# A change to a kernel

A Trainium2 kernel in Tile. Each change is traced through the code before it is run; then its result is given, and at the end why.

## The inputs

From the reference program:

~~~python
D_MODEL = 1024
BATCH = 1
SEQ = 512
DEPTH = 2
CHUNK = 64
Q_BLOCK = 128
MEM_LEN = 256
N_MIXERS = 2
ROPE_THETA = 500000.0
LN_EPS = 1e-5
DEEPNORM_ALPHA = (2.0 * DEPTH) ** 0.25
DEEPNORM_BETA = (8.0 * DEPTH) ** -0.25
DIFF_HEADS = 8
DIFF_HEAD_DIM = 64
DIFF_ROPE_DIM = DIFF_HEAD_DIM // 4
MLA_HEADS = 8
MLA_Q_RANK = 256
MLA_KV_RANK = 256
MLA_ROPE_DIM = 32
MLA_NOPE_DIM = 96
MLA_V_DIM = 128
IDX_HEADS = 16
IDX_DIM = 64
IDX_ROPE_DIM = IDX_DIM // 4
IDX_TOPK_MAX = 256
MEM_HEADS = 4
MEM_HEAD_DIM = D_MODEL // MEM_HEADS
N_GROUPS = 4
EXPERTS_PER_GROUP = 4
N_EXPERTS = N_GROUPS * EXPERTS_PER_GROUP
EXPERT_TOP_K = 2
EXPERT_FF = 512
N_DIFF_LAYERS = (DEPTH + 1) // 2
N_DSA_LAYERS = DEPTH // 2
kernel_name = "hybrid_diff_dsa_hmoe_deepnorm_encoder"
~~~

The reference program's inputs, by name, type and shape:

~~~text
x: float32 [1, 512, 1024]
mem: float32 [1, 256, 1024]
positions: int32 [1, 512]
a_w_in: float32 [1, 1024, 3072]
a_lambda: float32 [1, 4, 64]
a_subln_g: float32 [1, 128]
a_w_out: float32 [1, 1024, 1024]
b_w_in: float32 [1, 1024, 624]
b_q_norm_g: float32 [1, 256]
b_kv_norm_g: float32 [1, 256]
b_w_uq: float32 [1, 256, 1024]
b_w_qidx: float32 [1, 256, 1024]
b_w_uk: float32 [1, 8, 256, 96]
b_w_uv: float32 [1, 8, 256, 128]
b_w_out: float32 [1, 1024, 1024]
mem_w_kv: float32 [1024, 2048]
xa_w_q: float32 [2, 1024, 1024]
xa_w_out: float32 [2, 1024, 1024]
moe_w_group: float32 [2, 1024, 4]
moe_b_group: float32 [2, 4]
moe_w_expert: float32 [2, 1024, 16]
moe_b_expert: float32 [2, 16]
moe_w_gate: float32 [2, 16, 1024, 512]
moe_w_up: float32 [2, 16, 1024, 512]
moe_w_down: float32 [2, 16, 512, 1024]
ln_g: float32 [2, 3, 1024]
ln_b: float32 [2, 3, 1024]
~~~

## The kernel

This version passes the check below. Parts that the changes do not touch are left out, as marked.

~~~python
import math
import re
from contextlib import ExitStack
import numpy as np
import concourse.bass as bass
import concourse.tile as tile
from concourse import mybir
from concourse._compat import with_exitstack
from concourse.masks import make_identity
F32 = mybir.dt.float32
F32R = mybir.dt.float32r
F16 = mybir.dt.float16
BF16 = mybir.dt.bfloat16
I32 = mybir.dt.int32
AF = mybir.ActivationFunctionType
ALU = mybir.AluOpType
AX = mybir.AxisListType
ENG = mybir.EngineType
P = 128
D = 1024
S = 512
NT = S // P
MEM = 256
NE = 16
CHUNK = 64
EPS = 1e-5
ALPHA = (2.0 * 2) ** 0.25
NEG = -1.0e30
TOPK = 128
CAP = 128
NONE = 600
BIG = 4096.0
NX = 6
S0 = 2
DBL = (5, 11)
HP = 400
FILL = [["q2"], ["v1", "q3"], ["q4"], ["v2", "q5"], ["m0", "q6"], ["v3", "q7"], ["m1", "m2"], ["m3"]]
NFIRST = 3
RING = 7
EX = 8
XN = 57
DSA0 = ("P0", "P1", "F0 P2", "F1 P3")
DSA = ("F2 q0 F3 q1 s0 s1 q2 s2 q3 s3 u0 u1 u2 u3 "
       "k0 k1 k2 k3 k4 k5 k6 k7 v0 v1 v2 v3 x1 a0 x2 a1 x3 a2 a3")
LNS = 768
TG = 2
TLNS = 1024
TMAN = {mybir.EngineType.DVE}
SCT = 4
WB = 6
RB = 3
TWO_PI = 2.0 * math.pi
# ... lines 53 to 55 left out
RMAGIC = 1.5 * 2.0 ** 23
PI_IN = 3.1415925
IF_ENG = [ENG.PE, ENG.DVE, ENG.Activation, ENG.Pool, ENG.SP]
@with_exitstack
def encoder(ctx: ExitStack, tc: tile.TileContext, I, out):
    nc = tc.nc
    const = ctx.enter_context(tc.tile_pool(name="const", bufs=1))
    sb = ctx.enter_context(tc.tile_pool(name="sb", bufs=2))
    ps = ctx.enter_context(tc.tile_pool(name="ps", bufs=2, space=bass.MemoryType.PSUM))
    dr = ctx.enter_context(tc.tile_pool(name="dr", bufs=1, space=bass.MemoryType.DRAM))
    def mm(name):
        return ps.tile([P, 512], F32, tag="mm", name=name, bufs=2)
    def tp(name):
        return ps.tile([P, 512], F32, tag="tp", name=name, bufs=2)
    def sc2(name):
        return ps.tile([P, 1024], F32, tag="sc", name=name, bufs=2)
    BUFS = dict(a=3, b=2, c=2, d=2, e=2, f=2, g=2)
    def t4(tag, name, shape=None, dtype=F32):
        return sb.tile(shape or [P, 1024], dtype, tag=tag, name=name, bufs=BUFS[tag])
    def t2(tag, name, shape=None, dtype=F32):
        return sb.tile(shape or [P, 512], dtype, tag=tag, name=name, bufs=BUFS[tag])
    def act8(name, shape, dtype=F32R):
        return sb.tile(shape, dtype, tag="act", name=name, bufs=8)
    def w8(name, shape, dtype=F32R):
        return sb.tile(shape, dtype, tag="W", name=name, bufs=WB)
    def r8(name, shape):
        return sb.tile(shape, F32, tag="R", name=name, bufs=RB)
    class Tall:
        def __init__(self, name, dtype=F32R):
            self.t = [act8(f"{name}{q}", [P, 4, S], dtype) for q in range(2)]
        def __call__(self, k, c=slice(0, S)):
            return self.t[k // 4][:, k % 4, c]
    def small(name, shape, dtype=F32, bufs=2):
        return sb.tile(shape, dtype, tag="_" + re.sub(r"\d+", "", name), name=name, bufs=bufs)
    ctx.enter_context(tc.manual_schedule(engines={ENG.SP, ENG.Pool}))
    ident = const.tile([P, P], F32, name="ident")
    make_identity(nc, ident)
    junk = const.tile([P, 1024], BF16, name="junk")
    iota = sb.tile([P, P], F32, tag="e", name="iotaw", bufs=BUFS["e"])
    nc.gpsimd.iota(iota, pattern=[[1, P]], base=0, channel_multiplier=0, allow_small_or_imprecise_dtypes=True)
    iota16 = const.tile([P, P], F16, name="iota16")
    nc.vector.tensor_copy(iota16, iota)
    pidx = const.tile([P, 1], F32, name="pidx")
    nc.gpsimd.iota(pidx, pattern=[[0, 1]], base=0, channel_multiplier=1, allow_small_or_imprecise_dtypes=True)
    tokm = const.tile([P, NT], F16, name="tokm")
    tokf = const.tile([P, NT], F32, name="tokf")
# ... lines 102 to 104 left out
    tokp = const.tile([P, NT, 3], F32, name="tokp")
# ... lines 106 to 109 left out
    iotab = const.tile([P, P], F32, name="iotab")
    nc.vector.tensor_scalar(iotab, iota, BIG, None, op0=ALU.add)
    tri = const.tile([P, P], BF16, name="tri")
    nc.vector.tensor_scalar(tri, iota, pidx, None, op0=ALU.is_gt)
    iota_w = iota
    iota = const.tile([P, NE], F32, name="iota")
    nc.vector.tensor_copy(iota, iota_w[:, 0:NE])
    ones_b = const.tile([P, P], BF16, name="ones_b")
    nc.vector.memset(ones_b, 1.0)
    mrow = const.tile([1, P], BF16, name="mrow")
    nc.vector.memset(mrow[:, 0:CHUNK], NEG)
    nc.vector.memset(mrow[:, CHUNK:P], 0.0)
    mcol = const.tile([1, P], BF16, name="mcol")
    nc.vector.memset(mcol[:, 0:CHUNK], 0.0)
    nc.vector.memset(mcol[:, CHUNK:P], 1.0)
    posi = const.tile([P, NT], I32, name="posi")
    nc.gpsimd.dma_start(posi, I["positions"].rearrange("o (t p) -> p (o t)", p=P))
    CS = const.tile([P, NT, 32], F32, name="CS")
    SN = const.tile([P, NT, 32], F32, name="SN")
    CSD = const.tile([P, NT, 16], F32, name="CSD")
    SND = const.tile([P, NT, 16], F32, name="SND")
    def rope_tables():
        fr = const.tile([P, 16], F32, name="fr")
# ... lines 133 to 135 left out
        posf = const.tile([P, NT], F32, name="posf")
# ... lines 137 to 157 left out
    def rsqrt(x, n, name, mul, add):
# ... lines 159 to 173 left out
        return y
    def wsplit(raw, hi, lo, scale=None, chunks=1):
        if scale is None:
            n = raw.shape[1] // chunks
            for c in (slice(j * n, j * n + n) for j in range(chunks)):
                nc.scalar.activation(hi[:, c], raw[:, c], AF.Copy)
                nc.vector.tensor_tensor(lo[:, c], raw[:, c], hi[:, c].bitcast(F32), op=ALU.subtract)
        else:
            for k in range(raw.shape[1]):
                nc.scalar.activation(hi[:, k], raw[:, k], AF.Copy, scale=scale(k))
                nc.vector.scalar_tensor_tensor(lo[:, k], raw[:, k], scale(k), hi[:, k].bitcast(F32),
                                               op0=ALU.mult, op1=ALU.subtract)
        return hi, lo
    class Stream:
        def __init__(self):
            self.units, self.raw, self.n = [], {}, 0
        def add(self, name, src, shape=(P, 8, 256), scale=None, alloc=w8, depth=RB):
            loads = src if callable(src) else (lambda raw: [(raw, src)])
            self.units.append((name, loads, list(shape), scale, alloc, depth))
        def ahead(self, depth, q=nc.sync):
            for m in range(self.n, min(self.n + depth, len(self.units))):
                if m not in self.raw:
                    nm, loads, shape, _, alloc, _ = self.units[m]
                    self.raw[m] = r8(f"{nm}r", shape)
                    for sl, src in loads(self.raw[m]):
                        q.dma_start(sl, src)
        def get(self, name, chunks=1):
            n = self.n
            nm, _, shape, scale, alloc, depth = self.units[n]
            assert nm == name, (nm, name)
            self.ahead(1)
            W = wsplit(self.raw[n], alloc(name + "h", shape), alloc(name + "l", shape), scale, chunks)
            self.n += 1
            self.ahead(depth)
            return W
    U = Stream()
    def ts(t):
        return slice(t * P, (t + 1) * P)
    def mm3(o, terms):
        n = len(terms)
        for i, (lh, ll, rh, rl) in enumerate(terms):
            nc.tensor.matmul(o, lh, rh, start=i == 0, stop=False)
            nc.tensor.matmul(o, lh, rl, start=False, stop=False)
            nc.tensor.matmul(o, ll, rh, start=False, stop=i == n - 1)
    def split_evac(hi, lo, src):
        nc.scalar.activation(hi, src, AF.Copy)
        nc.vector.tensor_sub(lo, src, hi.bitcast(F32))
    def to_T(src, hT, t, name, halves=False):
        if halves:
            pts = [mm(f"{name}{q}") for q in range(2)]
# ... lines 224 to 237 left out
    def rope(dst, src, cs, sn, n, half, name):
        c = cs.unsqueeze(1).to_broadcast([P, n, 2 * half])
        t1 = small("rpa", [P, n, 2 * half], bufs=1)
        t2 = small("rpb", [P, n, 2 * half], bufs=1)
        nc.vector.tensor_tensor(t1, src, c, op=ALU.mult)
        nc.vector.tensor_tensor(t2[:, :, 0:half], src[:, :, half:],
                                sn[:, 0:half].unsqueeze(1).to_broadcast([P, n, half]), op=ALU.mult)
        nc.vector.tensor_tensor(t2[:, :, half:], src[:, :, 0:half],
                                sn[:, half:].unsqueeze(1).to_broadcast([P, n, half]), op=ALU.mult)
        nc.vector.tensor_tensor(dst, t1, t2, op=ALU.add)
    def load_gb(i, j, q=nc.gpsimd):
        g = t4("a", f"g{i}{j}")
        q.dma_start(g, I["ln_g"][i, j].partition_broadcast(P))
        b = t4("a", f"b{i}{j}")
        q.dma_start(b, I["ln_b"][i, j].partition_broadcast(P))
        return g, b
    def ln_stats(hx, sums, name, eps=EPS):
        nmu = small(name + "m", [P, 1])
        if len(sums) == 2:
            nc.vector.tensor_scalar(nmu, sums[0], sums[1], -1.0 / D, op0=ALU.add, op1=ALU.mult)
        else:
            nc.vector.tensor_scalar(nmu, sums[0], -1.0 / D, None, op0=ALU.mult)
        ss = small(name + "s", [P, 1])
        nc.scalar.activation(junk, hx, AF.Square, bias=nmu, accum_out=ss)
        return nmu, rsqrt(ss, 1, name, 1.0 / D, eps)
    def ln_scale(hx, nmu, gb):
        nc.vector.scalar_tensor_tensor(hx, hx, nmu, gb[0], op0=ALU.add, op1=ALU.mult)
    last_shift = [None]
    def ln_shift(hx, rstd, gb, n=LNS):
        c = slice(0, n)
        last = nc.vector.scalar_tensor_tensor(hx[:, c], hx[:, c], rstd, gb[1][:, c], op0=ALU.mult, op1=ALU.add)
        if n < D:
            c = slice(n, D)
            nc.gpsimd.tensor_scalar(hx[:, c], hx[:, c], rstd, None, op0=ALU.mult)
            nc.gpsimd.tensor_tensor(hx[:, c], hx[:, c], gb[1][:, c], op=ALU.add)
        last_shift[0] = last
    def out_proj(oT, src, ij, name, after, R=None, pre=None):
# ... lines 275 to 277 left out
        for hf in range(2):
            W = [U.get(f"{name}w{hf}{q}") for q in range(2)]
# ... lines 280 to 299 left out
    def reload(src, name, tags="abcd", q=nc.gpsimd, t0=0):
        hx = []
        for t, tag in enumerate(tags, t0):
            x = t4(tag, f"{name}{t}")
            q.dma_start(x, src[ts(t), :])
            hx.append(x)
        return hx
    def diff_attention(x_ap):
        w_in = I["a_w_in"][0]
        hT = (Tall("xTh"), Tall("xTl"))
# ... lines 310 to 325 left out
        nlam = const.tile([P, 1], F32, name="nlam")
# ... lines 327 to 333 left out
        def qk_proj(h):
            W = U.get(f"wqk{h}") if h else W0
# ... lines 336 to 368 left out
        def v_proj(g):
            W = U.get(f"wv{g}")
            vs[g] = t4("b", f"V{g}", [P, NT, 256])
            for th in range(2):
                pv = mm(f"pv{g}{th}")
                for u in range(2):
                    c = ts(2 * th + u)
                    mm3(pv[:, u * 256:(u + 1) * 256],
                        [(hT[0](k, c), hT[1](k, c), W[0][:, k, :], W[1][:, k, :]) for k in range(8)])
                nc.any.tensor_copy(vs[g][:, 2 * th:2 * th + 2, :], pv.rearrange("p (u n) -> p u n", u=2))
        def attend(h):
            V = vs[h // 2][:, :, ts(h % 2)]
            Q, K = qkT[h][:, 0], qkT[h][:, 1]
# ... lines 382 to 434 left out
    mk_d = dr.tile([4, P, 2, MEM], F32, name="mk_d")
    mv_d = dr.tile([4, P, 2, MEM], F32, name="mv_d")
    memT = []
    def mem_T():
        mh = w8("memTh", [P, 8, MEM])
        ml = w8("memTl", [P, 8, MEM])
        for u in range(2):
            mt = t4("d", f"mem{u}")
            nc.sync.dma_start(mt, I["mem"][0, u * P:(u + 1) * P, :])
            pt = sc2(f"mT{u}")
            for k in range(8):
                nc.tensor.transpose(pt[:, k * P:(k + 1) * P], mt[:, k * P:(k + 1) * P], ident)
            v = pt.rearrange("p (k n) -> p k n", k=8)
            split_evac(mh[:, :, ts(u)], ml[:, :, ts(u)], v)
        memT.extend([mh, ml])
    def mem_kv(h):
# ... lines 451 to 453 left out
        W = U.get(f"mwk{h}")
# ... lines 455 to 462 left out
        W = U.get(f"mwv{h}")
# ... lines 464 to 471 left out
    def mem_attention(i, hT):
        oT = (Tall(f"xoTh{i}"), Tall(f"xoTl{i}"))
        Qs = {}
        def q_proj(h):
            nm = f"{i}{h}"
            W = U.get(f"xwq{nm}")
            Q = Qs[h] = t4("a", f"xQ{nm}", [P, 2, S])
            o = [mm(f"xq{nm}{dt}") for dt in range(2)]
            for hf in range(2):
                c = slice(hf * 256, hf * 256 + 256)
                for dt in range(2):
                    mm3(o[dt][:, c], [(W[0][:, k, ts(dt)], W[1][:, k, ts(dt)], hT[0](k, c), hT[1](k, c))
                                      for k in range(8)])
            for dt in range(2):
                nc.any.tensor_copy(Q[:, dt, :], o[dt])
        def attend(h):
            nm = f"{i}{h}"
            Q = Qs[h]
# ... lines 490 to 528 left out
    h_d = dr.tile([S, D], F32, name="h_d")
    acc_d = dr.tile([S, D], F32, name="acc_d")
# ... lines 531 to 554 left out
        pt = tp(f"hTf{nm}")
# ... lines 556 to 569 left out
    def router_logits(R, t, stats):
        lg, rc = R["lg"][:, t, :], R["c"]
        nc.vector.scalar_tensor_tensor(lg, rc[:, 0:20], stats[0], lg, op0=ALU.mult, op1=ALU.add)
        nc.vector.tensor_tensor(lg, lg, R["lp"][:, 0:20], op=ALU.add)
        nc.vector.scalar_tensor_tensor(lg, lg, stats[1], rc[:, 20:40], op0=ALU.mult, op1=ALU.add)
    def router(i, R):
        lg = R["lg"]
        V = nc.vector
        n_ = [0]
        def T(shape, dtype=F32):
            n_[0] += 1
            if shape[1:] == [NT, NE] and dtype == F32:
                return sb.tile(shape, dtype, tag="rt", name=f"rt{i}_{n_[0]}", bufs=12)
            return sb.tile(shape, dtype, tag=f"rt{n_[0]}", name=f"rt{i}_{n_[0]}", bufs=1)
        def bc(x, n):
            return x.unsqueeze(2).to_broadcast([P, NT, n])
        def first(val, mx, n):
            m = T([P, NT, n])
            V.tensor_tensor(m, val, bc(mx, n), op=ALU.is_lt)
            V.scalar_tensor_tensor(m, m, 1000.0, iota[:, 0:n].unsqueeze(1).to_broadcast([P, NT, n]),
                                   op0=ALU.mult, op1=ALU.add)
            ix = T([P, NT])
            V.tensor_reduce(ix, m, axis=AX.X, op=ALU.min)
            oh = T([P, NT, n])
            V.tensor_tensor(oh, iota[:, 0:n].unsqueeze(1).to_broadcast([P, NT, n]), bc(ix, n), op=ALU.is_equal)
            return ix, oh
# ... lines 596 to 600 left out
        _, gsel = first(g, gm, 4)
# ... lines 602 to 614 left out
        sel = T([P, NT, 16])
        V.tensor_tensor(sel, oh1, oh2, op=ALU.add)
# ... lines 617 to 627 left out
        V.scalar_tensor_tensor(posm, pre, BIG, sel, op0=ALU.add, op1=ALU.mult)
# ... lines 629 to 707 left out
        V.tensor_reduce(xs, xm, axis=AX.X, op=ALU.add)
        V.tensor_scalar(xs, xs, float(NE - 1), None, op0=ALU.min)
        ex = T([P, NE])
        V.tensor_tensor(ex, exc, srv, op=ALU.subtract)
# ... lines 712 to 720 left out
    def expert_units(i, e):
        def w(nm):
            a = I["moe_w_" + nm][i]
            return a[e] if isinstance(e, int) else a[bass.ds(e, 1)].rearrange("o a b -> (o a) b")
        us = []
        for nm in ("gate", "up"):
            for kh in range(2):
                us.append((w(nm)[kh * 512:(kh + 1) * 512, :].rearrange("(k p) f -> p k f", p=P), [P, 4, 512]))
        for q in range(2):
            us.append((w("down")[q * 256:(q + 1) * 256, :].rearrange("(k p) f -> p k f", p=P), [P, 2, 1024]))
        return us
    last_ix = [None]
    def slot_tokens(pos, nm):
        o = tp(f"pi{nm}")
        for t in range(NT):
            oh = sb.tile([P, P], F16, tag="oh", name=f"oh{nm}{t}", bufs=2)
            nc.vector.tensor_scalar(oh, iota16, pos[:, t:t + 1], None, op0=ALU.is_equal)
            nc.tensor.matmul(o[:, 0:1], oh, tokm[:, t:t + 1], start=t == 0, stop=t == NT - 1)
        idx = small(f"ix{nm}", [P, 1], I32)
        last_ix[0] = nc.vector.tensor_scalar(idx, o[:, 0:1], float(NONE), None, op0=ALU.add)
        return idx
    def slot_rows(who, cv, e, base, nm):
        pw = small(f"pw{nm}", [P, NT, 8], bufs=3)
        pv = small(f"pv{nm}", [P, NT, 8], bufs=2)
        pb = small(f"pb{nm}", [P, NT, 6], BF16, bufs=3)
        for k, o in enumerate((pw, pv)):
            nc.vector.scalar_tensor_tensor(o, who[k].unsqueeze(2).to_broadcast([P, NT, 8]), e, cv[k],
                                           op0=ALU.is_equal, op1=ALU.mult)
# ... lines 749 to 751 left out
        for t in range(NT):
            oh.append(sb.tile([P, P], BF16, tag="ohf", name=f"oh{nm}{t}", bufs=4))
# ... lines 754 to 757 left out
        return pw, pb, oh
    def slot_sums(rows, nm):
        o = tp(f"pi{nm}")
        for t in range(NT):
            nc.tensor.matmul(o[:, 0:6], rows[2][t], rows[1][:, t, :], start=t == 0, stop=t == NT - 1)
        return o
    def slot_out(rows, o, nm):
        sw = small(f"sw{nm}", [P, 2], bufs=8)
        nc.vector.tensor_reduce(sw, o[:, 0:6].rearrange("p (a b) -> p a b", a=2), axis=AX.X, op=ALU.add)
        idx = small(f"sx{nm}", [P, 1], I32, bufs=8)
        nc.vector.tensor_scalar(idx, sw[:, 1:2], float(NONE), None, op0=ALU.add)
        return idx, sw[:, 0:1], rows[0]
    def slots(who, cv, e, base, nm):
        rows = slot_rows(who, cv, e, base, nm)
        return slot_out(rows, slot_sums(rows, nm), nm)
    def gather_begin(nm):
        x = t4("a", f"xg{nm}")
        nc.gpsimd.memset(x, 0.0)
        return x
    def gather(idx, x):
        nc.gpsimd.indirect_dma_start(out=x, out_offset=None, in_=h_d[:, :],
                                     in_offset=bass.IndirectOffsetOnAxis(ap=idx[:, 0:1], axis=0),
                                     bounds_check=S - 1, oob_is_err=False)
    def turn_mm(x, nm):
        pt = sc2(f"xgT{nm}")
        for k in range(8):
            nc.tensor.transpose(pt[:, ts(k)], x[:, ts(k)], ident)
        return pt.rearrange("p (k n) -> p k n", k=8)
    def turn_out(pt, nm, both=None):
        if both is None:
            both = (t4("b", f"xh{nm}", [P, 8, P], F32R), t4("c", f"xl{nm}", [P, 8, P], F32R))
        split_evac(both[0], both[1], pt)
        return both
    def ff_in(o, kh, xT, W):
        for k in range(4):
            a = 4 * kh + k
            for j, (l, r) in enumerate(((0, 0), (0, 1), (1, 0))):
                nc.tensor.matmul(o, xT[l][:, a, :], W[r][:, k, :], start=a == j == 0, stop=a == 7 and j == 2)
    def hid_T(hid, nm):
        pt = tp(f"hT{nm}")
        for f in range(4):
            nc.tensor.transpose(pt[:, ts(f)], hid[:, ts(f)], ident)
        return pt
    def hid_split(pt, nm, tag="e"):
        hs = [t2(tag, f"hs{v}{nm}", [P, 512], F32R) for v in "hl"]
        split_evac(hs[0], hs[1], pt)
        return hs
    def put_back(py, ix, sw, nm):
        y = t4("d", f"y{nm}")
        nc.scalar.activation(y, py, AF.Copy, scale=sw)
        nc.gpsimd.indirect_dma_start(out=acc_d[:, :], out_offset=bass.IndirectOffsetOnAxis(ap=ix[:, 0:1], axis=0),
                                     in_=y, in_offset=None, bounds_check=S - 1, oob_is_err=False,
                                     compute_op=ALU.add)
    def down_part(q, py, hs, Dq, halves=(0, 1)):
        for f in range(2):
            for n in halves:
                c = slice(n * 512, (n + 1) * 512)
                for k, (a, b) in enumerate(((0, 0), (0, 1), (1, 0))):
                    nc.tensor.matmul(py[:, c], hs[a][:, ts(2 * q + f)], Dq[b][:, f, c], start=q == f == k == 0,
                                     stop=q == f == 1 and k == 2)
    def moe_order():
        order = []
        for p in range(NE):
            down = [(p - 1, 4), (p - 1, 5)] if p else []
            into = [(p, j) for j in range(4)]
            order += into + down if p + 1 < NE else into[:2] + down + into[2:] + [(p, 4), (p, 5)]
        return order
    ORDER = moe_order()
    def ring_slot(n):
        return n if n < XN else n + 1
    PERM, XU = {}, {}
    def moe(i, R, before, after, first):
        rt = router(i, R)
        xg, xT = {}, {}
        blocks = {p: ([p, NE + DBL.index(p)] if p in DBL else [p]) for p in range(NE)}
        for v in range(2):
            xg[v] = gather_begin(f"{i}_{v}")
        posm = next(rt)
        SX = {}
        def rows(v):
            p = v if v < NE else DBL[v - NE]
            return slot_rows(who, cv, prm[:, p:p + 1], None if v < NE else float(CAP), f"{i}_{v}")
        def block(j):
            nm = f"{i}_x{j}"
            ix, sw, _ = slots(who, cv, xtra["e"][:, j:j + 1], xtra["b"][:, j:j + 1], nm)
            nc.gpsimd.memset(XG, 0.0)
            gather(ix, XG)
            turn_out(turn_mm(XG, nm), nm, XT)
            ev = nc.values_load(xtra["ei"][0:1, j:j + 1], engines=[ENG.SP], min_val=0, max_val=NE - 1)
            us = expert_units(i, ev)
            def W(q):
                src, shape = us[q]
                hi, lo, raw = [t.rearrange("p (a b) -> p a b", a=shape[1]) for t in X + [XR]]
                nc.sync.dma_start(raw, src)
                nc.scalar.activation(hi, raw, AF.Copy)
                nc.vector.tensor_tensor(lo, raw, hi.bitcast(F32), op=ALU.subtract)
                return hi, lo
            pg, pu = mm(f"pg{nm}"), mm(f"pu{nm}")
            hid = t2("f", f"hid{nm}")
            for kh in range(2):
                ff_in(pg, kh, XT, W(kh))
            nc.scalar.activation(hid, pg, AF.Silu)
            for kh in range(2):
                ff_in(pu, kh, XT, W(2 + kh))
            nc.vector.tensor_tensor(hid, hid, pu, op=ALU.mult)
            hs = hid_split(hid_T(hid, nm), nm, "g")
            py = sc2(f"py{nm}")
            for q in range(2):
                down_part(q, py, hs, W(4 + q))
            put_back(py, ix, sw, nm)
        def extra(j):
            with tc.If(nx > j):
                block(j)
                if j + 1 < NX:
                    extra(j + 1)
        def last_select():
            sel = t2("g", f"bsel{i}", [P, S], F32R)
            ix = small(f"lx{i}", [P, 1])
            nc.vector.tensor_copy(ix, SX[NE - 1][0])
            for t in range(NT):
                nc.vector.tensor_scalar(sel[:, ts(t)], iota16, float(t * P), ix, op0=ALU.add, op1=ALU.is_equal)
            return sel, SX[NE - 1][2]
        unit = dict(enumerate(first))
        made = [len(first)]
        used = [0]
        def refill(slot):
            while made[0] < len(ORDER) and ring_slot(made[0]) <= slot + RING:
                n = made[0]
                if n == XN and not X:
                    X.extend((act8, w8)[n % 7 % 2](f"X{i}{k}", [P, 2048]) for k in range(2))
                    if slot + RING == n:
                        return
                p, j = ORDER[n]
                unit[n] = U.get(f"mw{i}_{p}_{j}")
                made[0] += 1
        def take(p, j):
            n = used[0]
            assert ORDER[n] == (p, j), (ORDER[n], p, j)
            used[0] += 1
            return unit.pop(n), ring_slot(n)
        X = []
        pg, pu, hid, pt, hs, py, R_ = {}, {}, {}, {}, {}, {}, {}
        def name(v):
            return f"{i}_{v}"
        def way_in(o, cur, p, j):
            W, n = take(p, j)
            for v in cur:
                if j % 2 == 0:
                    o[v] = mm(f"p{'gu'[j // 2]}{name(v)}")
                ff_in(o[v], j % 2, xT[v], W)
            return n
        def way_down(p):
            for q in range(2):
                W, n = take(p, 4 + q)
                for v in blocks[p]:
                    if q == 0:
                        py[v] = sc2(f"py{name(v)}")
                    down_part(q, py[v], hs[v], W)
                if q:
                    for v in blocks[p]:
                        put_back(py.pop(v), *SX[v][:2], name(v))
                yield n
        def turn(v):
            pt = turn_mm(xg.pop(v), name(v))
            return lambda: xT.__setitem__(v, turn_out(pt, name(v)))
        with tc.manual_schedule(engines={ENG.PE, ENG.Activation, ENG.DVE}):
            for v in range(S0):
                gather(slot_tokens(posm[:, :, v], name(v)), xg[v])
                if v == 0:
                    refill(3 - RING)
            turn(0)()
            prm, PERM[i] = next(rt)
            refill(4 - RING)
            who, cv = next(rt)
            refill(6 - RING)
            for p in range(NE):
                cur, nxt = blocks[p], blocks.get(p + 1, [])
                new = blocks.get(p + 2, []) + (list(range(S0)) if p == 0 else [])
                for v in new:
                    if v >= S0:
                        xg[v] = gather_begin(name(v))
                refill(way_in(pg, cur, p, 0))
                n = way_in(pg, cur, p, 1)
                for v in cur:
                    hid[v] = t2("f", f"hid{name(v)}")
                    nc.scalar.activation(hid[v], pg.pop(v), AF.Silu)
                refill(n)
                for v in new:
                    R_[v] = rows(v)
                    if len(new) > 1:
                        SX[v] = slot_out(R_[v], slot_sums(R_[v], name(v)), name(v))
                if p + 1 == NE:
                    for n in way_down(p - 1):
                        refill(n)
                refill(way_in(pu, cur, p, 2))
                n = way_in(pu, cur, p, 3)
                for v in new:
                    if v not in SX:
                        pt[v] = slot_sums(R_[v], name(v))
                for v in cur:
                    nc.vector.tensor_tensor(hid[v], hid[v], pu.pop(v), op=ALU.mult)
                    xT.pop(v)
                for v in new:
                    if v not in SX:
                        SX[v] = slot_out(R_[v], pt.pop(v), name(v))
                    if v >= S0:
                        gather(SX[v][0], xg[v])
                for v in nxt[:1]:
                    done = turn(v)
                    refill(n)
                    done()
                if not nxt:
                    refill(n)
                if p == 2:
                    xtra = next(rt)
                if 0 < p < NE - 1:
                    down = way_down(p - 1)
                    refill(next(down))
                    n = next(down)
                for v in nxt[1:]:
                    turn(v)()
                pts = [hid_T(hid[v], name(v)) for v in cur]
                for k, v in enumerate(cur):
                    hs[v] = hid_split(pts[k], name(v), "eg"[k])
                if 0 < p < NE - 1:
                    refill(n)
                if p == 4:
                    nx = nc.values_load(xtra["n"][0:1, 0:1], engines=IF_ENG, min_val=0, max_val=NX)
                if p + 3 == NE:
                    sel, wsel = last_select()
                if p == EX:
                    XG = gather_begin(f"{i}_x")
                    XT = (t4("b", f"Xh{i}", [P, 8, P], F32R), t4("c", f"Xl{i}", [P, 8, P], F32R))
                    XR = r8(f"XR{i}", [P, 2048])
                    extra(0)
        nm = name(NE - 1)
        hT = hs[NE - 1]
        W = [take(NE - 1, 4 + q)[0] for q in range(2)]
        hx = reload(acc_d, f"mhx{i}", "aaab")
        gb = (t4("c", f"mg{i}"), t4("b", f"mb{i}"))
        nc.sync.dma_start(gb[0], I["ln_g"][i, 2].partition_broadcast(P))
        if i == 0:
            U.ahead(RB)
        nc.sync.dma_start(gb[1], I["ln_b"][i, 2].partition_broadcast(P))
        py = sc2(f"py{nm}")
        yh, yl = (t4("d", f"by{v}{i}", [P, D], F32R) for v in "hl")
        down_part(0, py, hT, W[0])
        for n in range(2):
            c = slice(n * 512, (n + 1) * 512)
            down_part(1, py, hT, W[1], (n,))
            with tc.high_priority(offset=HP):
                split_evac(yh[:, c], yl[:, c], py[:, c])
        before()
        sums, nmu, ss = (small(f"m{v}{i}", [P, NT]) for v in "snq")
        def add(t):
            pc = sc2(f"pc{nm}{t}")
            for n in range(2):
                c = slice(n * 512, (n + 1) * 512)
                nc.tensor.matmul(pc[:, c], sel[:, ts(t)], yh[:, c], start=True, stop=False)
                nc.tensor.matmul(pc[:, c], sel[:, ts(t)], yl[:, c], start=False, stop=True)
            nc.vector.scalar_tensor_tensor(hx[t], pc, wsel[:, t, 1:2], hx[t], op0=ALU.mult, op1=ALU.add,
                                           accum_out=sums[:, t:t + 1])
            nc.vector.tensor_scalar(nmu[:, t:t + 1], sums[:, t:t + 1], -1.0 / D, None, op0=ALU.mult)
            nc.scalar.activation(junk, hx[t], AF.Square, bias=nmu[:, t:t + 1], accum_out=ss[:, t:t + 1])
# ... lines 1022 to 1035 left out
    def dsa(hT, W3):
# ... lines 1037 to 1041 left out
        widx = const.tile([P, NT, 16], F32, name="widx")
        pbs = {}
        def compress_mm(t):
            c = ts(t)
            pb = pbs[t] = sc2(f"bp{t}")
            p1, p2 = pb[:, 0:512], pb[:, 512:624]
            for j, W in enumerate(W3[0:2]):
                mm3(p1[:, j * 256:(j + 1) * 256],
                    [(hT[0](k, c), hT[1](k, c), W[0][:, k, :], W[1][:, k, :]) for k in range(8)])
            mm3(p2, [(hT[0](k, c), hT[1](k, c), W3[2][0][:, k, :], W3[2][1][:, k, :]) for k in range(8)])
# ... lines 1052 to 1106 left out
        def qi(t):
            if "qi" not in W2:
                with tc.issue_after(last_shift[0].ins):
                    W2["qi"] = U.get("bwqi")
            qproj(W2["qi"], t, 16, 8, CSD, SND, qiT, "qi")
        def uq(t):
            if "uq" not in W2:
                W2["uq"] = U.get("bwuq")
            qproj(W2["uq"], t, 8, 16, CS, SN, qT, "uq")
# ... lines 1116 to 1144 left out
        def uk(h):
            if "uk" not in W2:
                W2["uk"] = U.get("bwuk")
            Wuk = W2["uk"]
            o = mm(f"bk{h}")
            nc.tensor.matmul(o, emb, krT, start=True, stop=False)
            for k in range(2):
                for a, b in ((0, 0), (0, 1), (1, 0)):
                    nc.tensor.matmul(o, Wuk[a][:, k, h, :], cT[b][:, 2 + k, :], start=False,
                                     stop=k == 1 and a == 1)
            nc.scalar.activation(kT(h), o, AF.Copy)
        V = []
# ... lines 1157 to 1171 left out
        def topk(t):
            m = masks[t]
            for r in range(TOPK // 8):
                m8 = small(f"m8{t}{r}", [P, 8], bufs=4)
                nc.vector.max(m8, m)
                nc.vector.match_replace(out=m, in_to_replace=m8, in_values=m, imm_value=3.0e8 * NEG)
            nc.vector.tensor_scalar(m, m, 3.0e8 * NEG, NEG, op0=ALU.not_equal, op1=ALU.mult)
# ... lines 1179 to 1222 left out
        def run(order):
            for st in order.split():
                steps[st[0]](int(st[1:]))
        return run, oT
    gsub = const.tile([P, 1], F32, name="gsub")
    gq = const.tile([P, 2], F32, name="gq")
    gkv = const.tile([P, 2], F32, name="gkv")
    def plan():
        def k256(ap, c):
            return ap[:, c:c + 256].rearrange("(k p) n -> p k n", p=P)
        def k2(ap):
            return ap.rearrange("(k p) n -> p k n", p=P)
        w_in = I["a_w_in"][0]
        def qk(h):
            def loads(raw):
                return [(raw[:, :, ts(j)],
                         w_in[:, j * D + h * P:j * D + (h + 1) * P].rearrange("(k p) n -> p k n", p=P))
                        for j in range(2)]
            U.add(f"wqk{h}", loads)
        def v(g):
            U.add(f"wv{g}", k256(w_in, 2 * D + g * 256))
        def m(h):
            U.add(f"mwk{h}", k256(I["mem_w_kv"], h * 256))
            U.add(f"mwv{h}", k256(I["mem_w_kv"], D + h * 256))
        for f in ["q0", "v0", "q1"] + sum(FILL, []):
            dict(q=qk, v=v, m=m)[f[0]](int(f[1]))
        def proj(name, ap, scale=None):
            for hf in range(2):
                for q in range(2):
                    U.add(f"{name}w{hf}{q}", k256(ap, hf * 512 + q * 256), scale=scale)
        def bq(k):
            return gq[:, k:k + 1]
        def bkv(k):
            return gkv[:, k:k + 1]
        def heads(ap, w):
            def loads(raw):
                if w < P:
                    nc.gpsimd.memset(raw[:, :, :, 0:P - w], 0.0)
                return [(raw[:, k, :, P - w:], ap[:, ts(k), :].rearrange("h p n -> p h n")) for k in range(2)]
            return loads
        for i in range(2):
            if i == 0:
                proj("op0", I["a_w_out"][0], lambda k: gsub)
            else:
# ... lines 1267 to 1269 left out
                U.add("bwr", w_b[:, 512:624].rearrange("(k p) n -> p k n", p=P), (P, 8, 112),
                      alloc=lambda name, shape: t4("d", name, shape, F32R))
                U.add("bwqi", k2(I["b_w_qidx"][0]), (P, 2, D), bq)
                U.add("bwuq", k2(I["b_w_uq"][0]), (P, 2, D), bq)
# ... lines 1274 to 1279 left out
            for n, (p, j) in enumerate(ORDER):
                def loads(raw, i=i, p=p, j=j):
                    if (i, p) not in XU:
                        e = p
                        if p >= S0:
                            e = nc.values_load(PERM[i][0:1, p:p + 1], engines=[ENG.SP], min_val=0, max_val=NE - 1)
                        XU[i, p] = expert_units(i, e)
                    return [(raw, XU[i, p][j][0])]
                free = ORDER.index((S0, 0)) if n < RING else len(ORDER)
                U.add(f"mw{i}_{p}_{j}", loads, (P, 4, 512) if j < 4 else (P, 2, 1024),
                      alloc=(act8, w8)[ring_slot(n) % 7 % 2], depth=min(RB - (XN <= n < XN + 2), free - n - 1))
    plan()
    nc.gpsimd.dma_start(gsub, I["a_subln_g"].rearrange("o d -> d o"))
    nc.gpsimd.dma_start(gq, I["b_q_norm_g"].rearrange("o (k p) -> p (o k)", p=P))
    nc.gpsimd.dma_start(gkv, I["b_kv_norm_g"].rearrange("o (k p) -> p (o k)", p=P))
    x_ap = I["x"][0]
    h2_d = dr.tile([S, D], F32, name="h2_d")
    oT = diff_attention(x_ap)
    nl = 2
    for i in range(nl):
        hT = (Tall(f"hTh{i}"), Tall(f"hTl{i}"))
        def after0(t, h):
            nc.gpsimd.dma_start(h_d[ts(t), :], h)
            to_T(h, hT, t, f"hT{i}{t}")
        out_proj(oT, h2_d if i else x_ap, (i, 0), f"op{i}", after0)
        oT = mem_attention(i, hT)
        R = router_begin(i)
        def after1(t, h):
            nc.gpsimd.dma_start(h_d[ts(t), :], h)
            nc.sync.dma_start(acc_d[ts(t), :], h)
        first = []
        def pre(t):
            if t < NFIRST:
                first.append(U.get(f"mw{i}_{ORDER[t][0]}_{ORDER[t][1]}"))
        out_proj(oT, h_d, (i, 1), f"xp{i}", after1, R, pre)
        gT, W3, D3 = [], [], []
        def before():
            if i + 1 < nl:
                gT.extend([Tall("gTh"), Tall("gTl")])
                W3.extend(U.get(n, SCT) for n in ("bwq", "bwkv"))
                D3.extend(dsa(gT, W3))
        def after2(t, h):
            if i + 1 == nl:
                nc.sync.dma_start(out[0, ts(t), :], h)
            else:
                nc.sync.dma_start(h2_d[ts(t), :], h)
                to_T(h, gT, t, f"gT{i}{t}", True)
                if t == 0:
                    W3.append(U.get("bwr", SCT))
                D3[0](DSA0[t])
# ... lines 1330 to 1333 left out
_INS = ["x", "mem", "positions", "a_w_in", "a_lambda", "a_subln_g", "a_w_out",
# ... lines 1335 to 1338 left out
_OUTS = [((1, 512, 1024), "float32")]
def kernel(**inputs):
# ... lines 1341 to 1344 left out
    for name in _INS:
        a = np.ascontiguousarray(inputs[name])
        arrays[f"in_{name}_dram"] = a
        aps[name] = nc.dram_tensor(f"in_{name}_dram", a.shape, mybir.dt.from_np(a.dtype), kind="ExternalInput").ap()
    outs = [nc.dram_tensor(f"out_{i}_dram", shape, mybir.dt.from_np(np.dtype(d)), kind="ExternalOutput").ap()
# ... lines 1350 to 1355 left out
~~~

## The check

Each version is built for the chip and then run in the instruction-level simulator with its race detector on. The run must end, and the outputs must be finite and agree with the reference within bounds. A version can fail by a data race, a semaphore race, a deadlock, NaN or inf, wrong values, a read of memory that it has not written, or a refusal by the build. The simulator fills memory that was never written with NaN and refuses most reads of bytes that still belong to an earlier tile. Tile gives a tile its slot at its first write; tiles of one tag take their slots in the order in which the code first writes them, while other ready work may be reordered; a deadlock over slots is found when the kernel is built.

## Change 1, to the kernel above

~~~diff
--- before.py
+++ after.py
@@ -37,8 +37,6 @@
 FILL = [["q2"], ["v1", "q3"], ["q4"], ["v2", "q5"], ["m0", "q6"], ["v3", "q7"], ["m1", "m2"], ["m3"]]
 NFIRST = 3
 RING = 7
-EX = 8
-XN = 57
 DSA0 = ("P0", "P1", "F0 P2", "F1 P3")
 DSA = ("F2 q0 F3 q1 s0 s1 q2 s2 q3 s3 u0 u1 u2 u3 "
        "k0 k1 k2 k3 k4 k5 k6 k7 v0 v1 v2 v3 x1 a0 x2 a1 x3 a2 a3")
@@ -725,9 +723,9 @@
         us = []
         for nm in ("gate", "up"):
             for kh in range(2):
-                us.append((w(nm)[kh * 512:(kh + 1) * 512, :].rearrange("(k p) f -> p k f", p=P), [P, 4, 512]))
+                us.append((w(nm).rearrange("(p k) f -> p k f", p=P)[:, 4 * kh:4 * kh + 4, :], [P, 4, 512]))
         for q in range(2):
-            us.append((w("down")[q * 256:(q + 1) * 256, :].rearrange("(k p) f -> p k f", p=P), [P, 2, 1024]))
+            us.append((w("down").rearrange("(p k) f -> p k f", p=P)[:, 2 * q:2 * q + 2, :], [P, 2, 1024]))
         return us
     last_ix = [None]
     def slot_tokens(pos, nm):
@@ -781,7 +779,7 @@
     def turn_mm(x, nm):
         pt = sc2(f"xgT{nm}")
         for k in range(8):
-            nc.tensor.transpose(pt[:, ts(k)], x[:, ts(k)], ident)
+            nc.tensor.transpose(pt[:, ts(k)], x.rearrange("n (p k) -> n k p", k=8)[:, k, :], ident)
         return pt.rearrange("p (k n) -> p k n", k=8)
     def turn_out(pt, nm, both=None):
         if both is None:
@@ -796,7 +794,7 @@
     def hid_T(hid, nm):
         pt = tp(f"hT{nm}")
         for f in range(4):
-            nc.tensor.transpose(pt[:, ts(f)], hid[:, ts(f)], ident)
+            nc.tensor.transpose(pt[:, ts(f)], hid.rearrange("n (p k) -> n k p", k=4)[:, f, :], ident)
         return pt
     def hid_split(pt, nm, tag="e"):
         hs = [t2(tag, f"hs{v}{nm}", [P, 512], F32R) for v in "hl"]
@@ -804,7 +802,8 @@
         return hs
     def put_back(py, ix, sw, nm):
         y = t4("d", f"y{nm}")
-        nc.scalar.activation(y, py, AF.Copy, scale=sw)
+        for n, o in enumerate(py) if isinstance(py, list) else [(slice(None), py)]:
+            nc.scalar.activation(y if n == slice(None) else y[:, n * 512:(n + 1) * 512], o, AF.Copy, scale=sw)
         nc.gpsimd.indirect_dma_start(out=acc_d[:, :], out_offset=bass.IndirectOffsetOnAxis(ap=ix[:, 0:1], axis=0),
                                      in_=y, in_offset=None, bounds_check=S - 1, oob_is_err=False,
                                      compute_op=ALU.add)
@@ -812,8 +811,9 @@
         for f in range(2):
             for n in halves:
                 c = slice(n * 512, (n + 1) * 512)
+                o = py[n] if isinstance(py, list) else py[:, c]
                 for k, (a, b) in enumerate(((0, 0), (0, 1), (1, 0))):
-                    nc.tensor.matmul(py[:, c], hs[a][:, ts(2 * q + f)], Dq[b][:, f, c], start=q == f == k == 0,
+                    nc.tensor.matmul(o, hs[a][:, ts(2 * q + f)], Dq[b][:, f, c], start=q == f == k == 0,
                                      stop=q == f == 1 and k == 2)
     def moe_order():
         order = []
@@ -823,8 +823,6 @@
             order += into + down if p + 1 < NE else into[:2] + down + into[2:] + [(p, 4), (p, 5)]
         return order
     ORDER = moe_order()
-    def ring_slot(n):
-        return n if n < XN else n + 1
     PERM, XU = {}, {}
     def moe(i, R, before, after, first):
         rt = router(i, R)
@@ -842,7 +840,11 @@
             ix, sw, _ = slots(who, cv, xtra["e"][:, j:j + 1], xtra["b"][:, j:j + 1], nm)
             nc.gpsimd.memset(XG, 0.0)
             gather(ix, XG)
-            turn_out(turn_mm(XG, nm), nm, XT)
+            for q in range(2):
+                o = tp(f"xgT{nm}{q}").rearrange("p (k n) -> p k n", k=4)
+                for k in range(4):
+                    nc.tensor.transpose(o[:, k, :], XG.rearrange("n (p k) -> n k p", k=8)[:, 4 * q + k, :], ident)
+                split_evac(XT[0][:, 4 * q:4 * q + 4, :], XT[1][:, 4 * q:4 * q + 4, :], o)
             ev = nc.values_load(xtra["ei"][0:1, j:j + 1], engines=[ENG.SP], min_val=0, max_val=NE - 1)
             us = expert_units(i, ev)
             def W(q):
@@ -860,8 +862,8 @@
             for kh in range(2):
                 ff_in(pu, kh, XT, W(2 + kh))
             nc.vector.tensor_tensor(hid, hid, pu, op=ALU.mult)
-            hs = hid_split(hid_T(hid, nm), nm, "g")
-            py = sc2(f"py{nm}")
+            hs = hid_split(hid_T(hid, nm), nm)
+            py = [mm(f"py{nm}{n}") for n in range(2)]
             for q in range(2):
                 down_part(q, py, hs, W(4 + q))
             put_back(py, ix, sw, nm)
@@ -880,22 +882,16 @@
         unit = dict(enumerate(first))
         made = [len(first)]
         used = [0]
-        def refill(slot):
-            while made[0] < len(ORDER) and ring_slot(made[0]) <= slot + RING:
-                n = made[0]
-                if n == XN and not X:
-                    X.extend((act8, w8)[n % 7 % 2](f"X{i}{k}", [P, 2048]) for k in range(2))
-                    if slot + RING == n:
-                        return
-                p, j = ORDER[n]
-                unit[n] = U.get(f"mw{i}_{p}_{j}")
+        def refill(n):
+            while made[0] < min(len(ORDER), n + RING + 1):
+                p, j = ORDER[made[0]]
+                unit[made[0]] = U.get(f"mw{i}_{p}_{j}")
                 made[0] += 1
         def take(p, j):
             n = used[0]
             assert ORDER[n] == (p, j), (ORDER[n], p, j)
             used[0] += 1
-            return unit.pop(n), ring_slot(n)
-        X = []
+            return unit.pop(n), n
         pg, pu, hid, pt, hs, py, R_ = {}, {}, {}, {}, {}, {}, {}
         def name(v):
             return f"{i}_{v}"
@@ -925,86 +921,87 @@
                 gather(slot_tokens(posm[:, :, v], name(v)), xg[v])
                 if v == 0:
                     refill(3 - RING)
+            refill(5 - RING)
             turn(0)()
             prm, PERM[i] = next(rt)
-            refill(4 - RING)
             who, cv = next(rt)
             refill(6 - RING)
+            late = None
             for p in range(NE):
                 cur, nxt = blocks[p], blocks.get(p + 1, [])
-                new = blocks.get(p + 2, []) + (list(range(S0)) if p == 0 else [])
+                new = blocks.get(p + 2, [])
                 for v in new:
-                    if v >= S0:
-                        xg[v] = gather_begin(name(v))
+                    xg[v] = gather_begin(name(v))
+                    R_[v] = rows(v)
+                    if len(new) > 1:
+                        SX[v] = slot_out(R_[v], slot_sums(R_[v], name(v)), name(v))
+                        gather(SX[v][0], xg[v])
+                if late is not None:
+                    refill(late)
                 refill(way_in(pg, cur, p, 0))
                 n = way_in(pg, cur, p, 1)
                 for v in cur:
                     hid[v] = t2("f", f"hid{name(v)}")
                     nc.scalar.activation(hid[v], pg.pop(v), AF.Silu)
                 refill(n)
-                for v in new:
-                    R_[v] = rows(v)
-                    if len(new) > 1:
-                        SX[v] = slot_out(R_[v], slot_sums(R_[v], name(v)), name(v))
                 if p + 1 == NE:
                     for n in way_down(p - 1):
                         refill(n)
                 refill(way_in(pu, cur, p, 2))
                 n = way_in(pu, cur, p, 3)
-                for v in new:
-                    if v not in SX:
-                        pt[v] = slot_sums(R_[v], name(v))
+                if len(new) == 1:
+                    pt = slot_sums(R_[new[0]], name(new[0]))
                 for v in cur:
                     nc.vector.tensor_tensor(hid[v], hid[v], pu.pop(v), op=ALU.mult)
                     xT.pop(v)
-                for v in new:
-                    if v not in SX:
-                        SX[v] = slot_out(R_[v], pt.pop(v), name(v))
-                    if v >= S0:
-                        gather(SX[v][0], xg[v])
+                if len(new) == 1:
+                    v = new[0]
+                    SX[v] = slot_out(R_[v], pt, name(v))
+                    gather(SX[v][0], xg[v])
                 for v in nxt[:1]:
                     done = turn(v)
                     refill(n)
                     done()
-                if not nxt:
-                    refill(n)
+                if p == 0:
+                    for v in range(S0):
+                        R_[v] = rows(v)
+                        SX[v] = slot_out(R_[v], slot_sums(R_[v], name(v)), name(v))
                 if p == 2:
                     xtra = next(rt)
                 if 0 < p < NE - 1:
                     down = way_down(p - 1)
                     refill(next(down))
-                    n = next(down)
+                    late = next(down)
                 for v in nxt[1:]:
                     turn(v)()
                 pts = [hid_T(hid[v], name(v)) for v in cur]
                 for k, v in enumerate(cur):
                     hs[v] = hid_split(pts[k], name(v), "eg"[k])
-                if 0 < p < NE - 1:
-                    refill(n)
+                if p + 3 == NE:
+                    sel, wsel = last_select()
                 if p == 4:
                     nx = nc.values_load(xtra["n"][0:1, 0:1], engines=IF_ENG, min_val=0, max_val=NX)
-                if p + 3 == NE:
-                    sel, wsel = last_select()
-                if p == EX:
-                    XG = gather_begin(f"{i}_x")
-                    XT = (t4("b", f"Xh{i}", [P, 8, P], F32R), t4("c", f"Xl{i}", [P, 8, P], F32R))
-                    XR = r8(f"XR{i}", [P, 2048])
-                    extra(0)
+            W = [take(NE - 1, 4 + q)[0] for q in range(2)]
+            hT = hs[NE - 1]
+            py = sc2(f"py{i}_{NE - 1}")
+            down_part(0, py, hT, W[0])
+            for n in range(2):
+                down_part(1, py, hT, W[1], (n,))
+            X = [w8(f"X{i}{k}", [P, 2048]) for k in range(2)]
+            XR = act8(f"XR{i}", [P, 2048], F32)
+            XG = gather_begin(f"{i}_x")
+            XT = (t4("b", f"Xh{i}", [P, 8, P], F32R), t4("c", f"Xl{i}", [P, 8, P], F32R))
+            extra(0)
         nm = name(NE - 1)
-        hT = hs[NE - 1]
-        W = [take(NE - 1, 4 + q)[0] for q in range(2)]
         hx = reload(acc_d, f"mhx{i}", "aaab")
         gb = (t4("c", f"mg{i}"), t4("b", f"mb{i}"))
         nc.sync.dma_start(gb[0], I["ln_g"][i, 2].partition_broadcast(P))
         if i == 0:
             U.ahead(RB)
         nc.sync.dma_start(gb[1], I["ln_b"][i, 2].partition_broadcast(P))
-        py = sc2(f"py{nm}")
         yh, yl = (t4("d", f"by{v}{i}", [P, D], F32R) for v in "hl")
-        down_part(0, py, hT, W[0])
         for n in range(2):
             c = slice(n * 512, (n + 1) * 512)
-            down_part(1, py, hT, W[1], (n,))
             with tc.high_priority(offset=HP):
                 split_evac(yh[:, c], yl[:, c], py[:, c])
         before()
@@ -1287,7 +1284,7 @@
                     return [(raw, XU[i, p][j][0])]
                 free = ORDER.index((S0, 0)) if n < RING else len(ORDER)
                 U.add(f"mw{i}_{p}_{j}", loads, (P, 4, 512) if j < 4 else (P, 2, 1024),
-                      alloc=(act8, w8)[ring_slot(n) % 7 % 2], depth=min(RB - (XN <= n < XN + 2), free - n - 1))
+                      alloc=(act8, w8)[n % 7 % 2], depth=min(RB, free - n - 1))
     plan()
     nc.gpsimd.dma_start(gsub, I["a_subln_g"].rearrange("o d -> d o"))
     nc.gpsimd.dma_start(gq, I["b_q_norm_g"].rearrange("o (k p) -> p (o k)", p=P))
~~~

### Trace

1. The diff, in order.
   - `EX` and `XN` go, and `ring_slot` with them.
   - `expert_units`: gate, up and down are cut as `(p k) f` instead of `(k p) f`; the unit shapes stay.
   - `turn_mm` and `hid_T`: transposes read strided columns; outputs are still sc and tp PSUM.
   - `put_back` and `down_part`: `py` may be a list of two mm banks.
   - `block`: XG is turned through two tp tiles, hs uses tag e, py is two mm tiles.
   - `refill` and `take`: plain index n.
   - Main loop: gather order, `late`, rows for 0 and 1 at the end of p=0; the extra block moves after the loop, with X in W, XR in act, XG in a, XT in b and c.
   - The final `down_part` calls move ahead of `extra(0)`. Allocation uses `n % 7 % 2`, depth `min(RB, free-n-1)`.

2. Do the contraction indices still pair? Gate is 1024x512: with p=128, row = 8p+k, and unit kh holds k = 4kh..4kh+3, so `W[:, k, :]` is row 8p+4kh+k. `x.rearrange("n (p k) -> n k p", k=8)[:, k, :]` takes column 8p+k into `pt[:, ts(k)]`, partition p. `ff_in` uses a=4kh+k on both sides: equal. Down is 512x1024: row 4p+k, slice 2q..2q+1; `hid_T` puts column 4p+f at `ts(f)`, and `down_part` pairs `ts(2q+f)` with `Dq[:, f]`: equal. The block's own turn uses 4q+k for `XT[:, 4q+k, :]`, the same map. The order of sums alone changes.

3. Are the strided operands legal? The transpose input steps 8 or 4 fp32 elements along the free dim and keeps dim 0 as partitions; the Trainium skill says later dims are element steps within the partition, and that is all this needs. Shapes are [128,128] in, [128,128] out; o is one 2 KiB bank per tp tile. `split_evac` takes [P,4,128] on all three operands. In the weight loads the last dim is still a 512 or 1024 run. Legal.

4. `put_back` parses as `for n, o in (enumerate(py) if ... else [...])`. With a tile, n is `slice(None)`, so y whole; with a list, n=0,1 and y[:, 0:512], y[:, 512:1024]. All 1024 columns of y are written before the scatter. In `down_part`, each list bank gets start at q=f=k=0 and stop at q=f=1,k=2, so each has one first matmul of its own bank.

5. Ring by hand. n%7 = 0,2,4,6 go to act (4 units, 8 tiles, act has 8); 1,3,5 to W (6 tiles, WB=6). `first` makes 0..2. `refill(-4)` makes up to 3; `refill(-2)` makes 4 and 5; `refill(-1)` makes 6. Units 4 and 6 need the oT slots, whose readers in `out_proj` are earlier in the code; 0 and 2 fit the mem-attention hT slots. Do early loads touch PERM before it is set? `free` is ORDER.index((2,0)) = 10 (4, then 4+2). Get 5 allows min(3,4)=3, so 6..8; get 6 allows 3: 7..9, all p<2. Unit 10 loads at get 7, from `refill(0)` after `way_in(0,0)`, with PERM already set by `prm, PERM[i] = next(rt)`. Closed.

6. Middle and last trips. `late` holds n of (p-1,5); its refill needs unit n+7, whose ring place was freed by n, already issued on PE. At p=3 before `refill(late)`, units to late+6 exist, enough for nothing to be missing. At p=15 the take order is (15,0),(15,1), down 14, (15,2),(15,3), matching ORDER. The removed `if not nxt: refill(n)`: at (15,0), n=88, and n+8=96 makes all 96 units. Then takes (15,4),(15,5) are 94 and 95. Nothing starves.

7. Tag a, 3 slots. Before the loop xg0, xg1; p=0 adds xg2. p=1 adds xg3 after xg0 was turned. p=3 adds xg5 and xg16 with xg4 live: three, since xg3 was turned at p=2. p=4 adds xg6 to xg5 and xg16, after xg4 was turned at p=3. In the double case the gather follows its memset and idx on Pool, and idx comes from PE and DVE work issued before the next memset. No cycle.

8. Rows. ohf has 4 slots, one `rows` worth. At p=0: rows(2) at the top, its `slot_sums` after `way_in(pu)`, then rows(0) and its sums, then rows(1). Each set is read by PE before the next set in code order. For the double at p=3, rows(5), sums, rows(16), sums. pb has 3, pv 2; slots free by their last reader. SX[0] is first needed by `put_back` of block 0 at p=1, and is written at the end of p=0. SX[15] is written at p=13 before `last_select` in that same trip; `wsel` is a pw tile with no later write of tag `_pw_`, the block's being `_pw_x`.

9. Rebinding. `pt` becomes a tile, but `turn` has its own local. `py` becomes a tile after `way_down(14)` has run out, and `way_down(13)`, stopped after its second yield, is never resumed. block's `W`, `hs`, `py` are local. `X`, `XR`, `XG`, `XT` are bound before `extra(0)`. `hs[15]` exists before `hT`.

10. PSUM and tags around the extra block. The last py holds one sc slot throughout; the block now takes no sc, and `add` uses the other until py is evacuated. tp: slots, two turns, hid_T, each read before reuse. mm: pg, pu, then py[0] waits on Silu's read and py[1] on the multiply's; both precede them in code. Tag g keeps `sel` and the block's hs are in e, where hs[15] was last read by the `down_part` moved ahead. That move is what closes a deadlock otherwise possible on e.

11. SBUF around the block. X takes two W slots: units 90..95 are all consumed by then. XR takes one act slot, 8 KiB per partition as the others, F32 view. Does a prefetch clash? Get 95 has depth 96-95-1=0, so nothing more enters R until `U.ahead(RB)`. Afterwards gTh and gTl need 4 act, bwq and bwkv 4 W: XR and X are dead. b: Xh, hx3, mb in order; mb waits for Xh's readers in the block, all earlier. c: Xl and mg. No pool grows; XR left R.

12. X, XR and XT are first written inside the If, XG outside by `gather_begin`. Every reader of X, XR, XT is in the same block after its writer, so a block not taken reads none of them. `hx` reloads acc_d after the block's accumulating scatters in code order, and Tile orders the DRAM tile accesses. Lines inside `router` are left out, but the yields are consumed in the same order, and who, cv, xtra are only read longer; `next(rt)` never runs after p=2.

13. Weighing: no fault found. The riskiest new access is the py bank pair held in sc across the nested Ifs while the block runs, closed by the block using tp and mm only. Remaining doubt lies in slot waits inside the Ifs. The forecast is that it will pass.

Verdict before the run: it passes the check (chance of passing: 86 in 100).

### Result

The version passed the check. It also gave the right result on a Trainium2 chip.

## Why change 1 passed

A near version deadlocked:

~~~text
DeadlockException: Deadlock detected!
Tile hsh0_x0_8756 (needed by I-8633, BassTileConditionalBlock from kernel.py::871) is waiting for a slot of tag 'g' of pool 'sb' (bufs=2); only 1 of that tag's slots is held (by bsel0_8355), but this control-flow block can't start until as many are free as its body uses.
If the tiles on a line above must be live at the same time, raise bufs= for their tag or give some of them another tag.
  line 1348, in kernel: with tile.TileContext(nc, schedule_with_timeline_sim=True) as tc:
~~~

From that version to this one:

~~~diff
--- before.py
+++ after.py
@@ -863,5 +863,5 @@
                 ff_in(pu, kh, XT, W(2 + kh))
             nc.vector.tensor_tensor(hid, hid, pu, op=ALU.mult)
-            hs = hid_split(hid_T(hid, nm), nm, "g")
+            hs = hid_split(hid_T(hid, nm), nm)
             py = [mm(f"py{nm}{n}") for n in range(2)]
             for q in range(2):
~~~

The change moves `extra(0)` from `p == EX` (8) to after the expert loop. There `sel`, taken from tag g by `last_select()` at p=13, is still to be read by `add(t)`, after the block.

The rule comes from the message: a control-flow block cannot start until as many slots of a tag are free, or already held by tiles that its body uses, as its body uses. `hid_split` makes two tiles, and tag g has `BUFS` g=2. With `"g"` in the block, one slot held by `bsel0` leaves one free, and `add` comes only after the block: the near version's message names `hsh0_x0` and `bsel0`. The two versions differ in that one argument.

In this version `hid_split(hid_T(hid, nm), nm)` takes the default tag e, also two slots. hs[15] used e, but its last readers, `down_part(0, py, hT, W[0])` and `down_part(1, py, hT, W[1], (n,))`, now stand before `extra(0)`, so both slots can be free. Leaving those calls after the block would likely deadlock on e; not run.

The kernel before the change could use g in the block: at p=8 `sel` was not yet made, and the g tiles of expert 5's second block had been read at p=6. The near version stops in the build, so nothing of it reaches a chip; this version was right on one.

The trace in hindsight. The forecast was right. Step 10 decided it: "Tag g keeps `sel` and the block's hs are in e", with the moved `down_part` freeing e. It does not count the slots that a conditional needs free at its start, which is the message's rule.

Step 8 is false in "no later write of tag `_pw_`": layer 1 makes its 18 `slot_rows` tiles under the same tag, since digits are stripped from the name. Layer 0's `wsel` is read by `add` earlier in the code.

Step 5's claim about the oT and hT slots rests on `out_proj` and `mem_attention`, partly left out; step 12 on `router`. Step 13's doubt over slot waits inside the Ifs is settled by the pass.

To carry over. When a conditional block is moved in a Tile kernel, count for each tag its body uses the slots still held by other tiles, which the body does not use and which are read after the block, and check that bufs minus those covers the slots that the body uses.
